# A change to a kernel

A Trainium2 kernel in Tile. Each change is traced through the code before it is run; then its result is given, and at the end why.

## The inputs

From the reference program:

~~~python
D_MODEL = 1024
BATCH = 1
SEQ = 1024
DEPTH = 1
DEC_BATCH = 8
DEC_SEQ = 8
PAST_LEN = 8192
PAGE_SIZE = 128
N_HEADS_A = 4
HEAD_K = 128
HEAD_V = 128
QK_W = N_HEADS_A * HEAD_K
WIDTH_A = N_HEADS_A * HEAD_V
QKV_W = 2 * QK_W + WIDTH_A
CONV_W = 4
CHUNK = 64
POOL_WINDOWS = (2, 4, 8, 16)
N_POOL_GROUPS = 4
POOL_GROUP = 128
WIDTH_B = N_POOL_GROUPS * POOL_GROUP
POOL_HIST = 15
D_FF = 4 * D_MODEL
EPS = 1e-6
IN_SPLITS = (QK_W, QK_W, WIDTH_A, WIDTH_A, N_HEADS_A, N_HEADS_A, WIDTH_B, D_MODEL, D_MODEL)
IN_W = 2 * QK_W + 2 * WIDTH_A + 2 * N_HEADS_A + WIDTH_B + 2 * D_MODEL
kernel_name = 'hybrid_gdn_pool_decoder_step'
_drawn_inputs = setup_inputs
def setup_inputs(seed: int = 0) -> dict:
    key = jax.random.key(seed)
    ks = jax.random.split(key, 24)
    f32 = jnp.float32
    def nrm(k, shape, scale):
        return jax.random.normal(k, shape, f32) * scale
    dt = jnp.exp(jax.random.uniform(ks[8], (DEPTH, N_HEADS_A), f32, math.log(1e-3), math.log(1e-1)))
    return {
        'x_prompt': nrm(ks[0], (BATCH, SEQ, D_MODEL), 1.0),
        'x_sample': nrm(ks[1], (DEC_BATCH, DEC_SEQ, D_MODEL), 1.0),
        'state_conv': nrm(ks[2], (DEPTH, DEC_BATCH, CONV_W - 1, QKV_W), 1.0),
        'state_pool': nrm(ks[3], (DEPTH, DEC_BATCH, POOL_HIST, WIDTH_B), 1.0),
        'state_ssm': nrm(ks[4], (DEPTH, DEC_BATCH, N_HEADS_A, HEAD_K, HEAD_V), 0.5),
        'w_in': nrm(ks[5], (DEPTH, D_MODEL, IN_W), D_MODEL ** -0.5),
        'w_conv': nrm(ks[6], (DEPTH, CONV_W, QKV_W), CONV_W ** -0.5),
        'a_log': jnp.log(jax.random.uniform(ks[7], (DEPTH, N_HEADS_A), f32, 1.0, 16.0)),
        'dt_bias': dt + jnp.log(-jnp.expm1(-dt)),
        'w_onorm': 1.0 + nrm(ks[9], (DEPTH, HEAD_V), 0.02),
        'w_pool_mix': nrm(ks[10], (DEPTH, N_POOL_GROUPS, POOL_GROUP, POOL_GROUP), POOL_GROUP ** -0.5),
        'pool_scale': 1.0 + nrm(ks[11], (DEPTH, WIDTH_B), 0.02),
        'w_a_out': nrm(ks[12], (DEPTH, WIDTH_A, D_MODEL), WIDTH_A ** -0.5),
        'w_b_out': nrm(ks[13], (DEPTH, WIDTH_B, D_MODEL), WIDTH_B ** -0.5),
        'w_o': nrm(ks[14], (DEPTH, D_MODEL, D_MODEL), D_MODEL ** -0.5),
        'g_attn': 1.0 + nrm(ks[15], (DEPTH, D_MODEL), 0.02),
        'g_mlp': 1.0 + nrm(ks[16], (DEPTH, D_MODEL), 0.02),
        'w_up': nrm(ks[17], (DEPTH, D_MODEL, D_FF), D_MODEL ** -0.5),
        'w_down': nrm(ks[18], (DEPTH, D_FF, D_MODEL), D_FF ** -0.5),
        'g_final': 1.0 + nrm(ks[19], (D_MODEL,), 0.02),
    }
def setup_inputs(seed=0):
    import zlib
    import numpy as np
    out = dict(_drawn_inputs(seed))
    spreads = {}
    factors = {'w_onorm': 8.0, 'pool_scale': 6.136, 'g_mlp': 3.396, 'g_final': 2.846}
    for name, (base, spread) in spreads.items():
        noise = np.random.default_rng([zlib.crc32(name.encode()), seed]).standard_normal(out[name].shape)
        drawn = base * np.exp(spread * noise) if base else spread * noise
        out[name] = jnp.asarray(drawn.astype(out[name].dtype))
    for name, factor in factors.items():
        out[name] = (out[name] * factor).astype(out[name].dtype)
    return out
~~~

## The kernel

This version passes the check below. Parts that the changes do not touch are left out, as marked.

~~~python
# ... lines 1 to 4 stand in the diff
import concourse.tile as tile
from concourse import mybir
F32 = mybir.dt.float32
F32R = mybir.dt.float32r
BF16 = mybir.dt.bfloat16
I32 = mybir.dt.int32
AF = mybir.ActivationFunctionType
ALU = mybir.AluOpType
PSUM = bass.MemoryType.PSUM
DRAM = bass.MemoryType.DRAM
P = 128
D = 1024
KD = D // P
NT = 1088
# ... lines 19 to 23 left out
EPS = 1e-6
WINS = (2, 4, 8, 16)
HIST = 15
CT, CB = 544, 272
G, ORDER = 8, (0, 3, 2, 1, 4, 5, 6)
# ... lines 29 to 34 left out
C_CNT = 1160
C_W = 1186
C_ID = C_W
def constants():
# ... lines 39 to 53 left out
    at = C_CNT
    for w in WINS:
        c[:, at:at + w - 1] = 1.0 / np.arange(1, w, dtype=np.float32)[None, :]
        at += w - 1
    return c
class Builder:
# ... lines 60 to 62 left out
    def name(self, s):
        self.n += 1
        return f"{s}_{self.n}"
    def tr(self, out, in_, k=P):
        self.nc.tensor.transpose(out=out, in_=in_, identity=self.ident[0:k, 0:k])
    def rsqrt(self, x, cols):
        v = self.nc.vector
        y = self.sm.tile([P, cols], F32, name=self.name("rs"), tag=f"rs{cols}", bufs=4)
        t = self.sm.tile([P, cols], F32, name=self.name("rt"), tag=f"rt{cols}", bufs=2)
        v.tensor_scalar(out=y.bitcast(I32), in0=x.bitcast(I32), scalar1=-0.5, scalar2=MAGIC,
                        op0=ALU.mult, op1=ALU.add)
        for _ in range(3):
            v.tensor_mul(t, y, y)
            v.scalar_tensor_tensor(out=t, in0=t, scalar=-0.5, in1=x, op0=ALU.mult, op1=ALU.mult)
            v.scalar_tensor_tensor(out=y, in0=t, scalar=1.5, in1=y, op0=ALU.add, op1=ALU.mult)
        return y
    def rsqrt1(self, y, s, scale, eps):
        v = self.nc.vector
        x, z, t = (self.sm.tile([P, 1], F32, name=self.name("r1"), tag=f"r1{i}", bufs=3)[0:s.shape[0], :] for i in range(3))
        v.tensor_scalar(out=x, in0=s, scalar1=scale, scalar2=eps, op0=ALU.mult, op1=ALU.add)
        v.tensor_scalar(out=y.bitcast(I32), in0=x.bitcast(I32), scalar1=-0.5, scalar2=MAGIC,
                        op0=ALU.mult, op1=ALU.add)
        v.tensor_scalar(out=z, in0=x, scalar1=-0.5, scalar2=None, op0=ALU.mult)
        for _ in range(3):
            v.scalar_tensor_tensor(out=t, in0=y, scalar=z, in1=y, op0=ALU.mult, op1=ALU.mult)
            v.scalar_tensor_tensor(out=y, in0=t, scalar=1.5, in1=y, op0=ALU.add, op1=ALU.mult)
# ... lines 89 to 97 left out
    def weights(self, src, kb, hi=None, lo=None, raw=None, pool=None, early=False):
# ... lines 99 to 101 left out
        if pool:
            hi, lo = self.big(F32R), self.big(F32R)
        elif hi is None:
            hi, lo = self.wtile("wh"), self.wtile("wl")
        hi, lo = hi[:, 0:D], lo[:, 0:D]
# ... lines 107 to 112 left out
    def wtile(self, tag):
# ... lines 114 to 116 left out
        return self.wp.tile([P, D], F32R, name=self.name(tag), tag=tag, bufs=2)
    def mm3(self, ps, wh, wl, xh, xl, first, last):
        mm = self.nc.tensor.matmul
        mm(ps, lhsT=wh, rhs=xh, start=first, stop=False)
        mm(ps, lhsT=wh, rhs=xl, start=False, stop=False)
        mm(ps, lhsT=wl, rhs=xh, start=False, stop=last)
# ... lines 123 to 130 left out
        ps = self.psmm()
# ... lines 132 to 139 left out
    def drain(self, steps):
        while True:
            try:
                next(steps)
            except StopIteration as e:
                return e.value
    def pump(self, pe, side=0):
        for q, ns in ((self.side, side), (self.bulk, pe)):
# ... lines 148 to 155 left out
    def finish_until(self, q, name):
        while any(n == name for n, _ in q):
# ... lines 158 to 162 left out
    def build(self):
        tc, nc = self.tc, self.nc
        with ExitStack() as ctx, ExitStack() as ctx2:
            self.cp = ctx.enter_context(tc.tile_pool(name="cp", bufs=1))
            self.sm = ctx.enter_context(tc.tile_pool(name="sm", bufs=1))
            self.wp = ctx.enter_context(tc.tile_pool(name="wp", bufs=1))
            self.st = ctx.enter_context(tc.tile_pool(name="st", bufs=1))
            self.dp = ctx.enter_context(tc.tile_pool(name="dp", bufs=1, space=DRAM))
            ctxp = ctx.enter_context(ExitStack())
            self.pm = ctxp.enter_context(tc.tile_pool(name="pm", bufs=1, space=PSUM))
            ctxh = ctx.enter_context(ExitStack())
            self.cq = ctxh.enter_context(tc.tile_pool(name="cq", bufs=1))
            self.hp = ctxh.enter_context(tc.tile_pool(name="hp", bufs=1))
            self.xT_d = self.dp.tile([KD, P, NT], F32, name="xT_d")
            self.x1_d = self.dp.tile([KD, P, NT], F32, name="x1_d")
            self.F_d = self.dp.tile([16, 7, P, CT], F32, name="F_d")
            self.on_d = self.dp.tile([H, P, NT], F32, name="on_d")
            self.ta_d = self.dp.tile([KD, P, NT], F32, name="ta_d")
            self.tb_d = self.dp.tile([KD, P, NT], F32, name="tb_d")
            self.tz_d = self.dp.tile([H, P, NT], F32, name="tz_d")
# ... lines 183 to 187 left out
            self.bulk, self.side, self.due = deque(), deque(), {}
            rp = ctx2.enter_context(tc.tile_pool(name="rp", bufs=1, reuse_waits="tile"))
            self.rp = rp
            with tc.tile_pool(name="p0", bufs=1, reuse_waits="tile") as self.p0:
                self.start()
            with tc.tile_pool(name="g", bufs=1, reuse_waits="tile") as self.g:
                cuts = (0,) + (2, 5, 9, 18)
                for h in range(H):
                    self.bulk.extend(("gate", self.gate(*f)) for f in fills[cuts[h]:cuts[h + 1]])
                    if h < H - 1:
                        self.bulk.append((h + 1, self.head(h + 1)))
# ... lines 199 to 203 left out
                for h in range(H):
                    self.finish_until(self.bulk, h)
                    self.finish_until(self.side, (h, 1))
                    qkv = self.qkv
                    self.pump(500, 0)
                    prep = self.prepare(h, qkv)
                    self.chain(h, *qkv[0:2], prep)
                while self.bulk or self.side:
# ... lines 212 to 241 stand in the diff
        nc, a = self.nc, self.a
        warm = self.p0.tile([P, 1], F32, name="warm")
        nc.vector.memset(warm, 0.0)
        nc.scalar.activation(out=warm, in_=warm, func=AF.Exp)
        self.xt, raws = [], []
# ... lines 247 to 250 left out
        for t in range(NCH):
            rows = P if t < 8 else 64
            x = self.p0.tile([P, D], F32, name=self.name("x"), tag="x", bufs=9)
            src = a["x_prompt"][0, t * P:(t + 1) * P, :] if t < 8 else a["x_sample"].rearrange("b t d -> (b t) d")
            nc.sync.dma_start(out=x[0:rows, :], in_=src)
            self.xt.append(x)
            for i in {2: (0, 1, 2)}.get(t, ()):
                raw = self.p0.tile([P, D], F32, name=self.name("raw"), tag="raw", bufs=3)
                nc.sync.dma_start(out=raw.rearrange("p (k c) -> p k c", k=KD),
                                  in_=self.w_in(i * 512).rearrange("(k p) c -> p k c", p=P))
                raws.append(raw)
        ps = self.psch()
        self.tr(ps[:, 0:8], vec[0:8, :], 8)
# ... lines 264 to 266 left out
        self.ss = self.sm.tile([P, NCH], F32, name="ss1")
        extra = [self.wp.tile([P, D], F32R, name=f"w{i}", tag="wr", bufs=2) for i in range(2)]
        self.first = [self.weights(None, KD, raw=raws[0], early=True), self.weights(None, KD, raw=raws[1], early=True),
                      self.weights(None, KD, raw=raws[2], hi=extra[0], lo=extra[1], early=True)]
        self.stats = [self.stats1(0)]
        self.norm1(0)
        self.bulk.append((0, self.head0(0)))
        for tb in range(1, 3):
            self.norm1(tb)
            self.finish_until(self.bulk, 0)
            self.bulk.append((0, self.head0(tb)))
        self.setup()
        self.finish_until(self.bulk, 0)
    def setup(self):
# ... lines 281 to 283 left out
        vec = self.p0.tile([P, D], F32, name="vecb", tag="x", bufs=9)[:, 0:P]
# ... lines 285 to 288 left out
        ps = self.psch()
        self.tr(ps[:, 0:61], vec[0:61, :], 61)
# ... lines 291 to 299 left out
        sc = [self.p0.tile([P, D], F32, name=f"sc{i}", tag="x", bufs=9) for i in range(2)]
# ... lines 301 to 303 left out
        sp = self.p0.tile([P, D], F32, name="sp", tag="x", bufs=9)[:, 0:512]
        nc.sync.dma_start(out=sp[0:120, :], in_=a["state_pool"].rearrange("o b t c -> (o b t) c"))
        self.scT = self.cq.tile([P, 12, 24], F32, name="scT")
        ps = self.psch()
        for m in range(12):
            self.tr(ps[:, m * 24:(m + 1) * 24], sc[m // 6][0:24, m % 6 * P:(m % 6 + 1) * P], 24)
        nc.vector.tensor_copy(self.scT.rearrange("p m t -> p (m t)"), ps[:, 0:288])
        self.spT = self.cq.tile([P, 4, 120], F32, name="spT")
        ps = self.psch()
        for m in range(4):
            self.tr(ps[:, m * 120:(m + 1) * 120], sp[0:120, m * P:(m + 1) * P], 120)
        nc.vector.tensor_copy(self.spT.rearrange("p m t -> p (m t)"), ps[:, 0:480])
        zero = self.p0.tile([P, D], F32, name="zero", tag="x", bufs=9)[:, 0:512]
# ... lines 317 to 323 left out
    def stats1(self, tb):
        nc, ss = self.nc, self.ss
        n = TBS[tb][1]
        tiles = self.tiles1(tb)
        rstd = self.sm.tile([P, 3], F32, name=self.name("rstd"), tag="rs3", bufs=4)
        for j, (t, rows) in enumerate(tiles):
            junk = self.p0.tile([P, D], BF16, name=self.name("junk"), tag="junk", bufs=1)
            nc.scalar.activation(out=junk[0:rows, :], in_=self.xt[t][0:rows, :], func=AF.Square,
                                 accum_out=ss[0:rows, t:t + 1])
            self.rsqrt1(rstd[0:rows, j:j + 1], ss[0:rows, t:t + 1], 1.0 / D, EPS)
        psr = self.psch()
        for j, (t, rows) in enumerate(tiles):
            self.tr(psr[:, j * P:j * P + rows], rstd[0:rows, j:j + 1].broadcast_to([rows, P]), rows)
        rbc = self.p0.tile([P, 384], F32, name=self.name("rbc"), tag="rbc", bufs=2)
        nc.scalar.copy(out=rbc[:, 0:n], in_=psr[:, 0:n])
        return rbc
    def norm1(self, tb):
        nc = self.nc
        t0, n = TBS[tb]
        tiles = self.tiles1(tb)
        hi = self.hp.tile([P, KD, n], F32R, name=self.name("hi"), tag=f"hi{tb}", bufs=1)
        lo = self.hp.tile([P, KD, n], F32R, name=self.name("lo"), tag=f"lo{tb}", bufs=1)
        self.act.append((hi, lo))
        rbc = self.stats[tb]
        for k in range(KD):
# ... lines 349 to 357 left out
            if k % 4 == 0:
                xs = self.p0.tile([P, 4, 384], F32, name=self.name("xs"), tag="xs", bufs=2)
# ... lines 360 to 369 left out
    def gates(self):
        nc, a, v = self.nc, self.a, self.nc.vector
        A = self.g.tile([P, 512], F32, name="ga_", tag="o", bufs=2)
        B = self.g.tile([P, 512], F32, name="gb_", tag="o", bufs=2)
# ... lines 374 to 378 left out
        nc.scalar.copy(out=w[:, :, 0:8], in_=raw)
# ... lines 380 to 388 left out
        ps = self.pstr()
        for c in range(NCH):
            rows = P if c < 8 else 64
# ... lines 392 to 429 left out
        ps = self.psch()
# ... lines 431 to 443 left out
        ps = self.psch()
# ... lines 445 to 451 left out
        ps = self.psch()
# ... lines 453 to 457 left out
    def projected(self, m, tag, w):
        R = self.rp.tile([P, 1115], F32, name=self.name("R"), tag=tag, bufs=2)
# ... lines 460 to 463 left out
    def keep(self, state, tb, ps):
        nc = self.nc
        _, R, Rs = state
# ... lines 467 to 533 left out
    def prepare(self, h, qkv):
# ... lines 535 to 538 left out
        rows = lambda t, w: t[0:P * 512].rearrange("(p c) -> p c", c=512)[:, 0:w]
# ... lines 540 to 573 left out
        for _ in zip(*grow):
            self.pump(600, 600)
        return out
    def gt(self, tag, nb, bufs=2):
# ... lines 578 to 583 left out
        ps = self.pstr()
# ... lines 585 to 589 left out
    def products(self, h, qT, kT, c0, nb):
# ... lines 591 to 597 left out
        sq = self.sm.tile([P, 2, nb], F32, name=self.name("sqk"), tag=f"sqk{nb}", bufs=2)
# ... lines 599 to 606 left out
        def squares(src, which):
# ... lines 608 to 610 left out
            for i in range(nb):
                junk = g.tile([P, P], BF16, name=self.name("jk"), tag="jk", bufs=1)
# ... lines 613 to 615 left out
        ps = squares(kT, 1)
# ... lines 617 to 640 left out
    def grow(self, N, T, U):
# ... lines 642 to 648 left out
        Z = self.gt("Z", nb)
        ps = self.pstr()
# ... lines 651 to 655 left out
        ps = self.pstr()
# ... lines 657 to 661 left out
        Z = self.gt("Z", nb)
        ps = self.pstr()
# ... lines 664 to 670 left out
        ps = self.pstr()
# ... lines 672 to 682 left out
        Z = self.gt("Z", nb)
        ps = self.pstr()
# ... lines 685 to 687 left out
        nc.scalar.copy(out=Z[64:P, 0:256], in_=ps[64:P, 0:256])
        yield
        ps = self.pstr()
# ... lines 691 to 695 left out
    def chain(self, h, qT, kT, prep):
# ... lines 697 to 701 left out
        S = None
        for r in prep[0:2]:
            c0, nb, kd, vs, qk, U, br2, rq = (r[k] for k in ("c0", "nb", "kd", "vs", "qk", "U", "br2", "rq"))
            o = g.tile([P, 512], F32, name=self.name("o"), tag="o", bufs=2)
            for i in range(nb):
# ... lines 707 to 734 left out
                S = Sn
# ... lines 736 to 746 left out
    def small(self, tag, bufs=2):
# ... lines 748 to 760 left out
        ps = self.pstr()
# ... lines 762 to 802 left out
    def normed(self, h, c0, nb, o, rq):
        nc, v, g = self.nc, self.nc.vector, self.g
        so = self.sm.tile([P, nb], F32, name=self.name("so"), tag=f"so{nb}", bufs=2)
        for i in range(nb):
            junk = g.tile([P, P], BF16, name=self.name("jo"), tag="jo", bufs=1)
# ... lines 808 to 817 left out
        ps = self.pstr()
# ... lines 819 to 848 left out
    def pool_branch(self):
# ... lines 850 to 861 left out
        for gi, win in reversed(list(enumerate(WINS))):
            cnt = C_CNT + sum(WINS[:gi]) - gi
            w = self.weights(self.w_in(2056 + gi * P), KD)
            A, B = self.big(), self.big()
# ... lines 866 to 869 left out
            for tb, (t0, n) in enumerate(TBS):
                ps = self.gemm(w, 0, self.hT, tb)
                np_ = min(n, NP - t0)
                nc.scalar.copy(out=A[:, HIST + t0:HIST + t0 + np_], in_=ps[:, 0:np_])
                if np_ < n:
                    nc.scalar.copy(out=As[:, :, HIST:23], in_=ps[:, np_:n].rearrange("p (b t) -> p b t", t=8))
                tick()
            nc.gpsimd.tensor_copy(pt[:, gi, 0:15], A[:, NP:NP + 15])
            nc.gpsimd.tensor_copy(pt[:, gi, 15:79].rearrange("p (b t) -> p b t", t=8), As[:, :, HIST:23])
            L = HIST + NP
            src, srcs, step = A, As, 1
            other, others = B, Bs
            Cc = self.big() if win > 2 else None
            Cs = self.mx.tile([P, 8, 23], F32, name=self.name("Cs"), tag="As", bufs=4) if win > 2 else None
            while step < win:
                lo = 2 * step - 1
                v.tensor_tensor(out=other[:, lo:L], in0=src[:, lo:L], in1=src[:, lo - step:L - step], op=ALU.add)
                v.tensor_tensor(out=others[:, :, lo:23], in0=srcs[:, :, lo:23], in1=srcs[:, :, lo - step:23 - step],
                                op=ALU.add)
                if src is A:
                    src, srcs, other, others = other, others, Cc, Cs
                else:
                    src, srcs, other, others = other, others, src, srcs
                step *= 2
            pl = self.big()
            v.scalar_tensor_tensor(out=pl[:, win - 1:NP], in0=src[:, HIST + win - 1:L], scalar=1.0 / win,
                                   in1=A[:, HIST + win - 1:L], op0=ALU.mult, op1=ALU.subtract)
            v.tensor_tensor(out=pl[:, 0:win - 1], in0=src[:, HIST:HIST + win - 1], in1=C[:, cnt:cnt + win - 1],
                            op=ALU.mult)
            v.tensor_tensor(out=pl[:, 0:win - 1], in0=pl[:, 0:win - 1], in1=A[:, HIST:HIST + win - 1],
                            op=ALU.subtract)
            v.scalar_tensor_tensor(out=pl[:, NP:NT].rearrange("p (b t) -> p b t", t=8), in0=srcs[:, :, HIST:23],
                                   scalar=1.0 / win, in1=As[:, :, HIST:23], op0=ALU.mult, op1=ALU.subtract)
            pend.append((ticks + 3, self.pool_mix(gi, wm, pl)))
# ... lines 904 to 906 left out
        for f in self.rest:
            for i, _ in enumerate(f):
# ... lines 909 to 912 left out
        t = self.big()
        ps = self.psch()
        for gi in range(4):
            self.tr(ps[0:79, gi * P:(gi + 1) * P], pt[:, gi, :])
# ... lines 917 to 920 left out
    def pool_mix(self, gi, wm, pl):
        nc, v = self.nc, self.nc.vector
        hi, lo = self.big(F32R), self.big(F32R)
        for tb, (t0, n) in enumerate(TBS):
            ps = self.psch()
            nc.tensor.matmul(ps[:, 0:n], lhsT=wm[:, gi * P:(gi + 1) * P], rhs=pl[:, t0:t0 + n], start=True, stop=True)
            nc.scalar.activation(out=hi[:, t0:t0 + n], in_=ps[:, 0:n], func=AF.Copy, scale=self.p_scale(gi))
            v.scalar_tensor_tensor(out=lo[:, t0:t0 + n], in0=ps[:, 0:n], scalar=self.p_scale(gi),
                                   in1=hi[:, t0:t0 + n].bitcast(F32), op0=ALU.mult, op1=ALU.subtract)
            if tb < 2:
                yield True
        self.ob[gi] = hi, lo
    def sub(self, tiles):
        return lambda k, tb: tuple(t[:, TBS[tb][0]:TBS[tb][0] + TBS[tb][1]] for t in tiles[k])
    def split(self, hi, lo, f, eng=None):
        self.nc.scalar.copy(out=hi, in_=f)
        (eng or self.nc.vector).tensor_tensor(out=lo, in0=f, in1=hi.bitcast(F32), op=ALU.subtract)
    def gate_z(self, h):
# ... lines 939 to 941 left out
        hi, lo = self.big(F32R), self.big(F32R)
        for tb, (t0, n) in enumerate(TBS):
            on, t = self.tmp(), self.tmp()
            nc.gpsimd.dma_start(out=on[:, 0:n], in_=self.on_d[h, :, t0:t0 + n])
            nc.gpsimd.dma_start(out=t[:, 0:n], in_=self.tz_d[h, :, t0:t0 + n])
            v.tensor_tensor(out=on[:, 0:n], in0=on[:, 0:n], in1=t[:, 0:n], op=ALU.mult)
            self.split(hi[:, t0:t0 + n], lo[:, t0:t0 + n], on[:, 0:n])
# ... lines 949 to 956 stand in the diff
                u = []
                for i, (x, d) in enumerate(((self.oa, self.ta_d), (self.ob, self.tb_d))):
                    wk = [t[:, 4 * i:4 * i + 4, :] for t in w]
                    t = self.tmp()
                    nc.sync.dma_start(out=t[:, 0:n], in_=d[m, :, t0:t0 + n])
                    ps = self.gemm(wk, 0, self.sub(x), tb, 4)
                    v.scalar_tensor_tensor(out=t[:, 0:n], in0=t[:, 0:n], scalar=1.0, in1=ps, op0=ALU.add, op1=ALU.mult)
                    u.append(t)
                v.tensor_tensor(out=u[0][:, 0:n], in0=u[0][:, 0:n], in1=u[1][:, 0:n], op=ALU.add)
                for c in range(2):
                    lo, hi = max(t0, c * CT), min(t0 + n, (c + 1) * CT)
                    if lo < hi:
# ... lines 969 to 974 stand in the diff
        self.npp = getattr(self, "npp", -1) + 1
        return self.pp(("b1", "b2", "b1", "b3")[self.npp % 4])
    def halves(self, t):
# ... lines 978 to 985 stand in the diff
        cols = slice(c * CT, (c + 1) * CT)
        for i in range(KD):
            kt, j = i // 2, i % 2
            m = kt + 4 * j
            w = self.weights(self.a["w_o"][0, :, m * P:(m + 1) * P], KD)
            x = self.tmp()
            nc.sync.dma_start(out=x, in_=self.xT_d[m, :, cols])
            ps = self.ppn()
            for b in range(2):
                for k in range(KD):
                    xh, xl = (t[:, k % 2, b * CB:(b + 1) * CB] for t in self.mg[c][k // 2])
                    self.mm3(ps[:, b, 0:CB], w[0][:, k, :], w[1][:, k, :], xh, xl, k == 0, k == KD - 1)
            if c == 1 and i in (1, 4):
                self.norm2(0, self.acc0, i == 4)
            v.scalar_tensor_tensor(out=self.halves(x), in0=ps[:, :, 0:CB], scalar=0.5, in1=self.halves(x),
                                   op0=ALU.mult, op1=ALU.add)
            nc.gpsimd.dma_start(out=self.x1_d[m, :, cols], in_=x)
            if j == 0:
                F = self.fp.tile([P, 7, CB], F32, name=self.name("F"), tag="F", bufs=1)
            nc.scalar.activation(out=F[:, 2 * j:2 * j + 2, :], in_=self.halves(x), func=AF.Copy, scale=self.g_mlp(m))
            if i == 0:
                nc.scalar.activation(out=acc, in_=x, func=AF.Square)
            else:
                t = self.tmp()
                nc.scalar.activation(out=t, in_=x, func=AF.Square)
                nc.gpsimd.tensor_tensor(out=acc, in0=acc, in1=t, op=ALU.add)
# ... lines 1012 to 1017 stand in the diff
                sub(4, 1, 0)
                sub(5, 3, 4)
                sub(1, 3, 1)
                sub(6, 2, 5)
                for q, s in enumerate((0, 2, 5, 4, 1, 3, 6)):
                    self.split(ops[q][0][:, kt, :], ops[q][1][:, kt, :], F[:, s, :])
        if c == 0:
            self.acc0 = acc
        else:
            self.acc1 = acc
    def norm2(self, c, acc, second):
        nc, v = self.nc, self.nc.vector
        cuts = [(b, j, min(P, CB - j * P)) for b in range(2) for j in range(3)]
# ... lines 1031 to 1037 stand in the diff
            for n, (b, j, rows) in enumerate(cuts):
                v.tensor_scalar(out=ss[0:rows, n:n + 1], in0=ps[0:rows, n:n + 1], scalar1=1.0 / D, scalar2=EPS,
# ... lines 1040 to 1046 stand in the diff
    def a_raw(self, i):
        if not hasattr(self, "raws"):
            self.raws, self.aops, self.ss_ = {}, {}, {}
        if i < 16 and i not in self.raws:
            tag = ("wr", "wl")[i % 2]
            self.raws[i] = [self.wp.tile([P, 4, 256], F32, name=self.name("raw"), tag=tag, bufs=2) for _ in range(2)]
            for j, t in enumerate(self.raws[i]):
                self.nc.sync.dma_start(out=t, in_=self.a["w_up"][0, j * 512:(j + 1) * 512, i * 256:(i + 1) * 256]
                                       .rearrange("(k p) c -> p k c", p=P))
    def a_op(self, i, q):
        if i >= 16:
            return
        nc, v = self.nc, self.nc.vector
        half = lambda t, n: t[:, :, n * P:(n + 1) * P]
        r0, r1 = self.raws[i]
        a11, a21, a12, a22 = half(r0, 0), half(r0, 1), half(r1, 0), half(r1, 1)
        if q == 2:
            self.ss_[i] = self.fp.tile([P, 3, 512], F32, name=self.name("S"), tag="F", bufs=1)
        S = [self.ss_[i][:, n, :].rearrange("p (k c) -> p k c", k=4) for n in range(3)] if q >= 2 else None
        if q == 2:
            v.tensor_tensor(out=S[0], in0=a21, in1=a22, op=ALU.add)
            v.tensor_tensor(out=S[1], in0=S[0], in1=a11, op=ALU.subtract)
        elif q == 4:
            v.tensor_tensor(out=S[2], in0=a11, in1=a21, op=ALU.subtract)
# ... lines 1071 to 1077 stand in the diff
    def product(self, i, q, ps, c, first):
        ah, al = self.aops[i, q]
        bh, bl = self.B[c][q]
        mm, out = self.nc.tensor.matmul, ps[:, c, 0:CB]
        for k in range(4):
# ... lines 1083 to 1085 left out
    def up_pair(self, i, cs, side):
        nc, v = self.nc, self.nc.vector
        sl = slice(cs[0], cs[-1] + 1)
        at = lambda t: self.halves(t)[:, sl, :]
        b1, b2, b3 = (self.pp(t) for t in ("b1", "b2", "b3"))
        c1, c16, c5, c167, h21 = (None,) * 5
        def run(q, ps, first):
            for c in cs:
                self.product(i, q, ps, c, first)
        def copied(ps, t=None):
            t = self.tmp() if t is None else t
            nc.scalar.copy(out=at(t), in_=ps[:, sl, 0:CB])
            return t
        def done(src, t, row, n):
            rb = self.rb.rearrange("p (c n t) -> p n c t", c=2, n=2)[:, n, sl, :]
            v.scalar_tensor_tensor(out=at(t), in0=src, scalar=0.0, in1=rb, op0=ALU.max, op1=ALU.mult)
            nc.scalar.activation(out=at(t), in_=at(t), func=AF.Square)
            if (row, n) != (0, 1):
                keep(t, (0, 1, 5)[row + n])
        def keep(t, q):
            nc.sync.dma_start(out=self.F_d[i, q].rearrange("p (c t) -> p c t", c=2)[:, sl, :], in_=at(t))
        def less(o, a, b, q):
            nc.gpsimd.tensor_tensor(out=at(o), in0=at(a), in1=at(b), op=ALU.subtract)
            keep(o, q)
# ... lines 1110 to 1167 stand in the diff
                if g and n == 0:
# ... lines 1169 to 1199 stand in the diff
            _, _, f, args = self.ev.pop(0)
# ... lines 1201 to 1209 stand in the diff
        for j in range(2):
            src = self.a["w_down"][0, g * 512:(g + 1) * 512, pp * 512:(pp + 1) * 512]
            self.nc.sync.dma_start(out=r[j].rearrange("p (k c) -> p k c", k=2),
                                   in_=src.rearrange("(k j p) c -> j p k c", j=2, p=P)[j])
        self.raws[g, pp, "d"] = [[t.rearrange("p (n i c) -> p i n c", i=2, c=P)[:, i] for t in r] for i in range(2)]
    def da_sum(self, g, pp, q):
        po = self.nc.gpsimd
        (a11, a12), (a21, a22) = self.raws[g, pp, "d"]
        if (g, pp) not in self.ss_:
            if (g, pp) == (0, 0):
# ... lines 1220 to 1226 stand in the diff
        if q == 3:
            po.tensor_tensor(out=S[0], in0=a21, in1=a22, op=ALU.add)
        elif q == 2:
            po.tensor_tensor(out=S[1], in0=S[0], in1=a11, op=ALU.subtract)
        elif q == 4:
            po.tensor_tensor(out=S[2], in0=a11, in1=a21, op=ALU.subtract)
        elif q == 5:
            po.tensor_tensor(out=S[3], in0=a12, in1=S[1], op=ALU.subtract)
# ... lines 1235 to 1253 stand in the diff
        xv = lambda i, n: self.xs[pp, i, c][:, :, n * CB:(n + 1) * CB]
        def run(q, ps, first):
            for j, g in enumerate(gs):
                ah, al = self.aops[g, pp, q]
                bh, bl = (t.rearrange("p (k t) -> p k t", k=2) for t in self.bops[g, c, q])
                for p in range(2):
                    for k in range(2):
                        for n, (l, r) in enumerate(((ah, bh), (ah, bl), (al, bh))):
                            nc.tensor.matmul(ps[:, p, 0:CB], lhsT=l[:, k, p, :], rhs=r[:, k, :],
                                             start=first and j + k + n == 0,
                                             stop=j == len(gs) - 1 and k == 1 and n == 2, skip_group_check=not first)
        def copied(ps):
            t = self.halves(self.tmp())
            nc.scalar.copy(out=t, in_=ps[:, :, 0:CB])
# ... lines 1268 to 1297 stand in the diff
            def side():
                self.t += len(gs)
                self.events(self.t)
                if todo:
# ... lines 1302 to 1341 stand in the diff
            nc.sync.dma_start(out=self.o["y_prompt"][0, t0:t0 + n, :], in_=y[0:n, :])
        if n < rows:
            nc.sync.dma_start(out=self.o["y_sample"].rearrange("b t d -> (b t) d")[t0 + n - NP:t0 + rows - NP, :],
                              in_=y[n:rows, :])
_INS = ["x_prompt", "x_sample", "state_conv", "state_pool", "state_ssm", "w_in", "w_conv", "a_log", "dt_bias",
# ... lines 1347 to 1351 left out
def kernel(**inputs):
    import concourse.bacc as bacc
    from concourse.bass_utils import run_bass_kernel_spmd
# ... lines 1355 to 1363 left out
    return tuple(r.results[0][f"out_{n}_dram"] for n, _ in _OUTS)
~~~

## The check

Each version is built for the chip and then run in the instruction-level simulator with its race detector on. The run must end, and the outputs must be finite and agree with the reference within bounds. A version can fail by a data race, a semaphore race, a deadlock, NaN or inf, wrong values, a read of memory that it has not written, or a refusal by the build. The simulator fills memory that was never written with NaN and refuses most reads of bytes that still belong to an earlier tile. Tile gives a tile its slot at its first write; tiles of one tag take their slots in the order in which the code first writes them, while other ready work may be reordered; a deadlock over slots is found when the kernel is built.

## Change 1, to the kernel above

~~~diff
--- before.py
+++ after.py
@@ -1,4 +1,5 @@
 from collections import deque
+from heapq import heappop, heappush
 from contextlib import ExitStack
 import numpy as np
 import concourse.bass as bass
@@ -212,30 +213,31 @@
                     self.pump(1e4, 1e4)
                 self.rest = [self.gate(*f) for f in fills[cuts[H]:]]
             ctx2.close()
-            right = lambda nm: ctx.enter_context(tc.tile_pool(name=nm, bufs=1, side="right", reuse_waits="tile"))
-            self.X = right("X")
+            right = lambda nm, to: to.enter_context(tc.tile_pool(name=nm, bufs=1, side="right", reuse_waits="tile"))
+            ctxx = ExitStack()
+            self.X = right("X", ctxx)
             with tc.tile_pool(name="mx", bufs=1, side="right", reuse_waits="tile") as self.mx:
                 self.pool_branch()
                 ctxh.close()
-                self.Ya = ctx.enter_context(tc.tile_pool(name="Ya", bufs=1, reuse_waits="tile"))
-                self.Yb = ctx.enter_context(tc.tile_pool(name="Yb", bufs=1, reuse_waits="tile"))
+                self.Y = ctx.enter_context(tc.tile_pool(name="Y", bufs=1, reuse_waits="tile"))
                 self.outs()
             del self.mx
             ctxp.close()
+            ctxx.close()
+            self.X = right("Z", ctx)
+            self.places = ([(-300, ("Y", n)) for n in (16, 17)] + [(-290, ("X", n)) for n in range(18)]
+                           + [(-270 + n // 8, ("Y", n)) for n in range(16)])
             with tc.tile_pool(name="pu", bufs=1, space=PSUM, reuse_waits="tile") as self.pu:
-                self.fp = right("fp")
+                self.fp = right("fp", ctx)
                 self.rb = self.fp.tile([P, NT], F32, name="rb")
                 self.B = []
                 self.project(0)
                 self.project(1)
-                self.up_all()
-                self.down_all()
+                with tc.manual_schedule():
+                    self.up_all()
+                    self.down_all()
     def big(self, dt=F32):
         return self.X.tile([P, NT], dt, name=self.name("big"), tag="big", bufs=18)
-    def bigy(self, dt=F32, b=False):
-        if b:
-            return self.Yb.tile([P, NT], dt, name=self.name("bigyb"), tag="bigyb", bufs=8)
-        return self.Ya.tile([P, NT], dt, name=self.name("bigy"), tag="bigy", bufs=10)
     def tmp(self):
         return self.st.tile([P, 544], F32, name=self.name("tmp"), tag="tmp", bufs=5)
     def start(self):
@@ -949,8 +951,8 @@
         self.oa.append((hi, lo))
     def outs(self):
         nc, v = self.nc, self.nc.vector
-        self.mg = [[tuple(self.bigy(F32R, not c).rearrange("p (m t) -> p m t", m=2) for _ in range(2)) for _ in range(4)]
-                   for c in range(2)]
+        y = [self.place(("Y", n), F32R).rearrange("p (m t) -> p m t", m=2) for n in range(16)]
+        self.mg = [[(y[8 * c + 2 * k], y[8 * c + 2 * k + 1]) for k in range(4)] for c in range(2)]
         for m in range(KD):
             w = self.weights([self.a[k][0, :, m * P:(m + 1) * P] for k in ("w_a_out", "w_b_out")], KD)
             for tb, (t0, n) in enumerate(TBS):
@@ -969,6 +971,13 @@
                         g = self.mg[c][m // 2]
                         at = slice(lo - c * CT, hi - c * CT)
                         self.split(g[0][:, m % 2, at], g[1][:, m % 2, at], u[0][:, lo - t0:hi - t0])
+    def place(self, at, dt):
+        pool, n = at
+        return {"X": self.X, "Y": self.Y}[pool].tile([P, NT], dt, name=self.name("z"), tag=f"z{n}", bufs=1)
+    def slot(self, until, dt=F32R):
+        at = heappop(self.places)[1]
+        heappush(self.places, (until, at))
+        return self.place(at, dt)
     def pp(self, tag="b1"):
         return self.pu.tile([P, 2, 512], F32, name=self.name("pp"), tag=tag, bufs={"b1": 2}.get(tag, 1))
     def ppn(self):
@@ -978,8 +987,7 @@
         return t.rearrange("p (b t) -> p b t", b=2)
     def project(self, c):
         nc, v = self.nc, self.nc.vector
-        home = lambda q: self.big(F32R) if c == 0 or q < 2 else self.bigy(F32R, q < 6)
-        ops = [tuple(home(q).rearrange("p (k t) -> p k t", k=4) for _ in range(2)) for q in range(7)]
+        ops = [tuple(self.slot(2 * q - 12).rearrange("p (k t) -> p k t", k=4) for _ in range(2)) for q in range(7)]
         self.B.append(ops)
         home = (self.fp, "tq") if c == 0 else (self.st, "acc")
         acc = home[0].tile([P, CT], F32, name=self.name("acc"), tag=home[1], bufs=1)
@@ -1012,6 +1020,7 @@
             if j == 1:
                 if i == KD - 1 and c == 1:
                     self.a_raw(0)
+                    self.a_raw(1)
                     self.a_op(0, 0)
                     self.a_op(0, 1)
                 sub = lambda o, a, b: v.tensor_tensor(out=F[:, o, :], in0=F[:, a, :], in1=F[:, b, :], op=ALU.subtract)
@@ -1031,7 +1040,7 @@
         if not second:
             ss = self.sm.tile([P, 6], F32, name=self.name("ss2"), tag="ms6", bufs=2)
             v.memset(ss, 1.0)
-            ps = self.ppn()[:, 0, :]
+            ps = self.pp()[:, 0, :]
             for n, (b, j, rows) in enumerate(cuts):
                 nc.tensor.matmul(ps[0:rows, n:n + 1], lhsT=acc[:, b * CB + j * P:b * CB + j * P + rows],
                                  rhs=self.one, start=True, stop=True)
@@ -1040,7 +1049,7 @@
                                 op0=ALU.mult, op1=ALU.add)
             self.rstd2 = self.rsqrt(ss, 6)
             return
-        ps = self.ppn()
+        ps = self.pp()
         for n, (b, j, rows) in enumerate(cuts):
             self.tr(ps[:, b, j * P:j * P + rows], self.rstd2[0:rows, n:n + 1].broadcast_to([rows, P]), rows)
         nc.scalar.copy(out=self.halves(self.rb[:, c * CT:(c + 1) * CT]), in_=ps[:, :, 0:CB])
@@ -1071,7 +1080,7 @@
         elif q == 5:
             v.tensor_tensor(out=S[1], in0=a12, in1=S[1], op=ALU.subtract)
         src = (a11, a12, S and S[1], S and S[0], S and S[2], S and S[1], a22)[q]
-        t = self.bigy(F32R)
+        t = self.slot(q - 216 if i == 0 else 14 * (i - 16) + 2 * q + 2)
         hi, lo = (t[:, n * 512:(n + 1) * 512].rearrange("p (k c) -> p k c", k=4) for n in range(2))
         self.split(hi, lo, src)
         self.aops[i, q] = hi, lo
@@ -1110,58 +1119,64 @@
         def plus(ps, t):
             v.tensor_tensor(out=at(t), in0=at(t), in1=ps, op=ALU.add)
         run(0, b1, True)
+        side(0)
         c1 = copied(b1, self.fp.tile([P, CT], F32, name=self.name("tq"), tag="tq", bufs=1))
-        side(0)
         run(1, b2, True)
+        side(1)
         plus(b2[:, sl, 0:CB], c1)
         done(at(c1), c1, 0, 0)
-        side(1)
         run(2, b1, False)
+        side(2)
         c16 = copied(b1)
-        side(2)
         run(3, b3, True)
+        side(3)
         c5 = copied(b3)
-        side(3)
         run(4, b1, False)
+        side(4)
         c167 = copied(b1)
         plus(at(c167), c5)
         done(at(c5), c5, 1, 1)
-        side(4)
         run(5, b3, False)
+        side(5)
         plus(b3[:, sl, 0:CB], c16)
         done(at(c16), c16, 0, 1)
         t2, t4 = (self.wp.tile([P, D], F32, name=self.name("t24"), tag="wh", bufs=2)[:, 0:CT] for _ in range(2))
         less(c167, c16, c1, 3)
         less(c16, c5, c16, 4)
         less(t2, c5, c167, 2)
-        side(5)
         run(6, b1, False)
+        side(6)
         h21 = self.tmp()
         done(b1[:, sl, 0:CB], h21, 1, 0)
         less(t4, h21, t2, 6)
-        side(6)
     def up_all(self):
         def first(q):
+            self.t += 1
             if q + 2 < 7:
                 self.a_op(0, q + 2)
-            if q == 0:
-                self.a_raw(1)
             if q in (1, 4):
                 self.norm2(1, self.acc1, q == 4)
+        def second(q):
+            self.t += 1
+            if q == 0:
+                self.a_raw(2)
+            self.a_op(1, q)
+        self.t = -224
         self.up_pair(0, (0,), first)
-        self.up_pair(0, (1,), lambda q: self.a_op(1, q))
+        self.up_pair(0, (1,), second)
         for i in range(1, 16):
             def side(q):
+                self.t += 2
                 if q == 0:
-                    self.a_raw(i + 1)
+                    self.a_raw(i + 2)
                 self.a_op(i + 1, q)
                 if i == 14 and q == 3:
                     self.plan_down()
                 elif i == 15:
-                    self.events(2 * q - 12)
+                    self.events(self.t)
             self.up_pair(i, (0, 1), side)
     def plan_down(self):
-        self.steps, self.t = [], 0
+        self.steps = []
         for g in range(G):
             order = [(0, 0), (0, 1), (1, 1), (1, 0)]
             for n, (c, pp) in enumerate(order if g % 2 == 0 else [(1 - c, pp) for c, pp in order]):
@@ -1169,31 +1184,34 @@
                     self.steps[-1][0].append(g)
                 else:
                     self.steps.append(([g], c, pp))
-        use, t = {}, 0
+        use, self.until, t = {}, {}, 0
         for gs, c, pp in self.steps:
             for n, q in enumerate(ORDER):
                 for j, g in enumerate(gs):
-                    use.setdefault(("A", g, pp, q), t + n * len(gs) + j)
-                    use.setdefault(("B", g, c, q), t + n * len(gs) + j)
+                    for k in (("A", g, pp, q), ("B", g, c, q)):
+                        use.setdefault(k, t + n * len(gs) + j)
+                        self.until[k] = t + n * len(gs) + j + 1
             t += 7 * len(gs)
         self.end, self.bops, self.ev = t, {}, []
         at = lambda t, f, *args: self.ev.append((t, len(self.ev), f, args))
         for (kind, g, n, q), u in use.items():
             if kind == "B":
                 at(u - 13, self.db_load, g, n, q)
-                at(u - 5, self.db_op, g, n, q)
+                at(u - 6, self.db_op, g, n, q)
+                at(u - 5, self.low, "B", g, n, q)
             else:
                 u = 2 * u - 8 if (g, n) == (0, 0) else u
                 if q == 0:
-                    at(u - 16, self.da_raw, g, n)
+                    at(u - 20, self.da_raw, g, n)
                 if 2 <= q < 6:
-                    at(max(u - 9, -12), self.da_sum, g, n, q)
-                at(u - 5, self.da_op, g, n, q)
+                    at(max(u - 10, -12), self.da_sum, g, n, q)
+                at(u - 6, self.da_op, g, n, q)
+                at(u - 5, self.low, "A", g, n, q)
         for n, (pp, c) in enumerate(((0, 0), (1, 0), (1, 1), (0, 1))):
             at(7 * n - 8, self.x_load, pp, c)
         at(self.end - 40, self.g_load)
         self.ev.sort(key=lambda e: e[:2])
-        self.xs, self.ys = {}, {}
+        self.xs, self.ys, self.lows = {}, {}, {}
         self.events(-15)
     def events(self, t):
         while self.ev and self.ev[0][0] <= t:
@@ -1201,9 +1219,9 @@
             f(*args)
     def x_load(self, pp, c):
         for i in range(2):
-            x = self.xs[pp, i, c] = self.bigy(b=True).rearrange("q (p t) -> q p t", p=2)
+            x = self.xs[pp, i, c] = self.slot(1e6, F32).rearrange("q (p t) -> q p t", p=2)
             for p in range(2):
-                self.nc.scalar.dma_start(out=x[:, p, :], in_=self.x1_d[4 * pp + 2 * p + i, :, c * CT:(c + 1) * CT])
+                self.nc.sync.dma_start(out=x[:, p, :], in_=self.x1_d[4 * pp + 2 * p + i, :, c * CT:(c + 1) * CT])
     def da_raw(self, g, pp):
         tag = ("wr", "wl")[pp]
         r = [self.wp.tile([P, D], F32, name=self.name("raw"), tag=tag, bufs=2) for _ in range(2)]
@@ -1220,7 +1238,8 @@
                 t = self.fp.tile([P, 3, 512], F32, name=self.name("S"), tag="F", bufs=1)
                 S = [t[:, n, :] for n in (0, 1, 2, 1)]
             else:
-                t, u = (self.wp.tile([P, D], F32, name=self.name("S"), tag="wh", bufs=2) for _ in range(2))
+                t, u = (self.slot(9, F32) if g == 0 else
+                        self.wp.tile([P, D], F32, name=self.name("S"), tag="wh", bufs=2) for _ in range(2))
                 S = [z[:, n * 512:(n + 1) * 512] for z in (t, u) for n in range(2)]
             self.ss_[g, pp] = [s.rearrange("p (n c) -> p n c", c=P) for s in S]
         S = self.ss_[g, pp]
@@ -1235,19 +1254,25 @@
     def da_op(self, g, pp, q):
         (a11, a12), (a21, a22) = self.raws[g, pp, "d"]
         S = self.ss_.get((g, pp), (None,) * 4)
-        t = self.big(F32R) if pp else self.bigy(F32R)
+        t = self.slot(self.until["A", g, pp, q])
         hi, lo = (t[:, n * 512:(n + 1) * 512].rearrange("p (n c) -> p n c", c=P) for n in range(2))
-        self.split(hi, lo, (a11, a12, S[1], S[0], S[2], S[3], a22)[q])
+        f = (a11, a12, S[1], S[0], S[2], S[3], a22)[q]
+        self.nc.scalar.copy(out=hi, in_=f)
+        self.lows["A", g, pp, q] = hi, lo, f
         self.aops[g, pp, q] = [t.rearrange("p (k b) c -> p k b c", k=2) for t in (hi, lo)]
     def db_load(self, g, c, q):
-        t = self.big(F32R)
+        t = self.slot(self.until["B", g, c, q])
         hi, lo = (t[:, n * CT:(n + 1) * CT] for n in range(2))
         self.nc.sync.dma_start(out=lo.bitcast(F32).rearrange("p (k t) -> p k t", k=2),
                                in_=self.F_d[2 * g:2 * g + 2, q, :, c * CB:(c + 1) * CB].rearrange("k p t -> p k t"))
         self.bops[g, c, q] = hi, lo
     def db_op(self, g, c, q):
         hi, lo = self.bops[g, c, q]
-        self.split(hi, lo, lo.bitcast(F32))
+        self.nc.scalar.copy(out=hi, in_=lo.bitcast(F32))
+        self.lows["B", g, c, q] = hi, lo, lo.bitcast(F32)
+    def low(self, *k):
+        hi, lo, f = self.lows.pop(k)
+        self.nc.vector.tensor_tensor(out=lo, in0=f, in1=hi.bitcast(F32), op=ALU.subtract)
     def down_step(self, gs, c, pp, side):
         nc, v, po = self.nc, self.nc.vector, self.nc.gpsimd
         b1, b2, b3 = (self.pp(t) for t in ("b1", "b2", "b3"))
@@ -1268,30 +1293,15 @@
             return t
         def add(x, t, eng):
             eng.tensor_tensor(out=x, in0=x, in1=t, op=ALU.add)
-        run(0, b1, True)
-        c1 = copied(b1)
-        add(xv(0, 0), c1, po)
-        side()
-        run(3, b3, True)
-        add(xv(1, 1), b3[:, :, 0:CB], v)
-        side()
-        run(2, b1, False)
-        c16 = copied(b1)
-        add(xv(0, 1), c16, po)
-        side()
-        run(1, b2, True)
-        add(xv(0, 0), b2[:, :, 0:CB], v)
-        side()
-        run(4, b1, False)
-        c167 = copied(b1)
-        add(xv(1, 1), c167, po)
-        side()
-        run(5, b3, False)
-        add(xv(0, 1), b3[:, :, 0:CB], v)
-        side()
-        run(6, b1, False)
-        add(xv(1, 0), b1[:, :, 0:CB], v)
-        side()
+        for q in ORDER:
+            b = {0: b1, 3: b3, 2: b1, 1: b2, 4: b1, 5: b3, 6: b1}[q]
+            run(q, b, q in (0, 1, 3))
+            side()
+            if q in (0, 2, 4):
+                x = xv(*{0: (0, 0), 2: (0, 1), 4: (1, 1)}[q])
+                add(x, copied(b), po)
+            else:
+                add(xv(*{3: (1, 1), 1: (0, 0), 5: (0, 1), 6: (1, 0)}[q]), b[:, :, 0:CB], v)
     def down_all(self):
         todo = []
         for n, (gs, c, pp) in enumerate(self.steps):
@@ -1302,40 +1312,61 @@
                     todo.pop(0)()
             self.down_step(gs, c, pp, side)
             if n == len(self.steps) - 3:
-                todo.extend(lambda j=j, c=c, s=s: self.last_half(c, j, s) for j in range(5) for s in range(2))
+                self.outputs(c)
+                todo.extend(lambda j=j, c=c: self.last_tile(c, j, (0, 1)) for j in range(5))
+                todo.append(lambda c=c: self.last_rstd(c))
             elif n == len(self.steps) - 2:
-                todo.extend(lambda j=j, c=c: self.last_half(c, j, 1) for j in range(5))
+                self.outputs(c)
+                todo.extend(lambda j=j, c=c: (self.last_tile(c, j, (1,)), self.last_out(1 - c, j)) for j in range(5))
         for f in todo:
             f()
         for j in range(5):
-            self.last_half(c, j, 0)
+            self.last_tile(c, j, (0,))
+        self.last_rstd(c)
+        for j in range(5):
+            self.last_out(c, j)
     def g_load(self):
-        self.gf = self.big()[:, 0:D]
+        self.gf = self.slot(1e6, F32)[:, 0:D]
         self.nc.gpsimd.dma_start(out=self.gf, in_=self.a["g_final"].unsqueeze(0).broadcast_to([P, D]))
-    def last_half(self, c, j, s):
+    def outputs(self, c):
+        sq = self.sm.tile([P, 2, 6], F32, name=self.name("sqf"), tag="sqf", bufs=2)
+        self.nc.vector.memset(sq, 0.5)
+        self.ys[c] = sq, [self.slot(1e6, F32)[:, 0:D] for _ in range(5)], {}
+    def last_tile(self, c, j, halves):
         nc, v = self.nc, self.nc.vector
+        sq, y, held = self.ys[c]
         rows = min(P, CT - j * P)
-        if (c, j) not in self.ys:
-            sq = self.sm.tile([P, 2], F32, name=self.name("sqf"), tag="sqf", bufs=6)
-            self.ys[c, j] = self.big()[0:rows, 0:D], sq[0:rows, :]
-        y, sq = self.ys[c, j]
-        half = slice(s * 512, (s + 1) * 512)
-        ps = self.ppn()[0:rows, 0, :] if c == 0 and s == 0 else self.pp()[0:rows, 0, :]
-        for m in range(4):
-            self.tr(ps[:, m * P:(m + 1) * P], self.xs[s, m % 2, c][:, m // 2, j * P:j * P + rows])
-        junk = self.tmp()[0:rows, 0:512]
-        nc.scalar.activation(out=junk, in_=ps, func=AF.Square, accum_out=sq[:, s:s + 1])
-        done = (c, j, "half") in self.ys
-        self.ys[c, j, "half"] = True
-        if not done:
-            v.tensor_tensor(out=y[:, half], in0=ps, in1=self.gf[0:rows, half], op=ALU.mult)
-            return
-        ms, rstd = (self.sm.tile([P, 1], F32, name=self.name(t), tag=t, bufs=2)[0:rows, :] for t in ("msf", "rsf"))
-        v.tensor_tensor(out=ms, in0=sq[:, 0:1], in1=sq[:, 1:2], op=ALU.add)
-        self.rsqrt1(rstd, ms, 1.0 / D, EPS)
-        other = slice((1 - s) * 512, (2 - s) * 512)
-        nc.scalar.activation(out=y[:, other], in_=y[:, other], func=AF.Copy, scale=rstd)
-        v.scalar_tensor_tensor(out=y[:, half], in0=ps, scalar=rstd, in1=self.gf[0:rows, half], op0=ALU.mult, op1=ALU.mult)
+        if len(halves) == 2 or j % 2 == 0:
+            self.pair = self.pp() if halves != (0,) or j != 2 else self.pp("b2")
+        for s in halves:
+            ps = self.pair[0:rows, s if len(halves) == 2 else j % 2, :]
+            for m in range(4):
+                self.tr(ps[:, m * P:(m + 1) * P], self.xs[s, m % 2, c][:, m // 2, j * P:j * P + rows])
+        for s in halves:
+            ps = self.pair[0:rows, s if len(halves) == 2 else j % 2, :]
+            junk = self.tmp()[0:rows, 0:512]
+            nc.scalar.activation(out=junk, in_=ps, func=AF.Square, accum_out=sq[0:rows, s, j:j + 1])
+            half = slice(s * 512, (s + 1) * 512)
+            if halves == (0,):
+                held[j] = ps
+            else:
+                v.tensor_tensor(out=y[j][0:rows, half], in0=ps, in1=self.gf[0:rows, half], op=ALU.mult)
+    def last_rstd(self, c):
+        v, sq = self.nc.vector, self.ys[c][0]
+        x = self.sm.tile([P, 6], F32, name=self.name("msf"), tag="ms6", bufs=2)
+        v.tensor_tensor(out=x, in0=sq[:, 0, :], in1=sq[:, 1, :], op=ALU.add)
+        v.tensor_scalar(out=x, in0=x, scalar1=1.0 / D, scalar2=EPS, op0=ALU.mult, op1=ALU.add)
+        self.ys[c, "rstd"] = self.rsqrt(x, 6)
+    def last_out(self, c, j):
+        nc, v = self.nc, self.nc.vector
+        _, ys, held = self.ys[c]
+        rows = min(P, CT - j * P)
+        y, rstd = ys[j][0:rows, :], self.ys[c, "rstd"][0:rows, j:j + 1]
+        todo = slice(512, D) if held else slice(0, D)
+        nc.scalar.activation(out=y[:, todo], in_=y[:, todo], func=AF.Copy, scale=rstd)
+        if held:
+            v.scalar_tensor_tensor(out=y[:, 0:512], in0=held[j], scalar=rstd, in1=self.gf[0:rows, 0:512],
+                                   op0=ALU.mult, op1=ALU.mult)
         t0 = c * CT + j * P
         n = max(0, min(rows, NP - t0))
         if n:
~~~

### Trace

1. The hunks in order.
- Imports gain `heappop, heappush`.
- `build`: X gets its own stack `ctxx` and is closed. Ya/Yb become Y. Pool Z takes X's side. `self.places` lists 36 slots. `manual_schedule` wraps up and down.
- `big` stays and `bigy` goes.
- `outs`: `mg` sits in Y z0..z15. `place` and `slot` are new.
- `project`: operands come from `slot(2q-12)`, and `a_raw(1)` moves earlier.
- `norm2`: uses tag b1 directly.
- `a_op`: takes a slot with a time.
- `up_pair`: each `side(q)` runs before the PSUM readers.
- `up_all`: has a clock from -224, and raws load one step earlier.
- `plan_down` and events: `until`, `low`, shifted times.
- `x_load` moves to the sync queue. `da_sum` uses slots for (0, 1). `da_op`/`db_op` split into copy and `low`.
- `down_step` becomes a loop. `down_all` and the output functions are rewritten.

2. Pools. Y holds 18 tiles of 4352 bytes, as Ya and Yb did (10+8). Z holds 18, as X did. The reshaped `sm` tag `sqf` is a few dozen bytes a tile. Z opens after X closes, and `oa`, `ob` in X are last read in `outs`, which is traced before `ctxx.close()`. Space does not grow noticeably.

3. Heap start. The list is ascending, hence a valid heap: Y16, Y17, X0..17, Y0..7 (-270), Y8..15 (-269). `project(0)` pops 14: Y16, Y17, X0..11. `project(1)` pops X12..17, Y0..7. Does that overwrite `mg`? `mg[0]` is Y0..7, read only by `project(0)`, already traced. `a_op(0, 0)` pops Y8, part of `mg[1]`, but it is called at `i == KD - 1` after that trip's `mm3` calls. Closed.

4. Up clock. `first` adds 7 and `second` 7 to -224, giving -210. Then i=1..15 adds 14 each: 0 at the end. At side(q) of pair i the clock is 14(i-16)+2q+2, exactly the `until` of `a_op(i,q)`, and that side follows `run(q)`. For i=0 the second pass gives q-216, also matching. `a_op(1,0)` takes Y15; `a_op(1,1)` at -215 takes `a_op(0,0)`'s slot, until -216. `a_op(2,0)` at -208 takes the one with until -210. B slots carry 2q-12, the clock after `run(q)` of i=15. No early reuse.

5. Raws. `a_raw(i + 2)` at q=0 of pair i reuses the tag of raw(i), whose last reader `a_op(i,6)` ran in pair i-1. `a_raw(2)` in `second(0)` follows all `a_op(0,·)`. `a_raw(1)` reuses "wl" after the last trip's matmuls. Fine.

6. `up_pair` order. `run(2,b1,False)` still follows `c1 = copied(b1, ...)`. `done` for c=1 needs `rb`, whose second half `norm2(1, ..., True)` writes in the first pass at q=4. `norm2`'s b1 has two buffers; in the first pass one is held by the pair, and the other by an earlier projection tile or by `norm2`'s own earlier tile, whose readers are already traced.

7. Down events. Steps number 25, `end` 224. For (0,0), `S[3]` aliases `S[1]`: does `da_sum` q=5 overwrite what the deferred `low` q=2 reads? u=-4, so low is at -9; the q=5 sum is at 2·5-8-10=-8. The sort puts low first. For (1,0) then (1,1) on "wh": the first tile is last touched at 22 and rewritten at 26; the second is read by low at 27 and rewritten at 29. Raws: (1,0)'s last low is at 29, `da_raw(2,0)` at 30. (0,1)'s slots until 9: last low is at 7.

8. Slot supply early. At clock -12 demand is 4 against 6 free; at -8, 12 against 16; at 0, 20 against 36. At 7: A(0,0) 7, B(0,0) 7, A(0,1) 7, B(0,1) 7, x 6, S 2 = 36, exactly full. B(0,0) starts freeing at 8, and the next request is at 9. It holds.

9. Steady state, period 28, the peak where the merged step ends: A 14, B 14, x 8 = 36. Full again, and it fits. At the end, `g_load` at 184 adds one permanent slot. At 203: A(7,0) 7, A(7,1) 7, B(7,1) 7, B(7,0) 7, x 8, g 1 = 37. One short. The 203 events that take a slot are `da_op` A(7,1,6), inserted first, which takes the last free slot, then `db_load(7,0,6)`, which pops the smallest `until`, 204: B(7,1,0), still to be read by `run(0)` of the step at 203.

10. Does that lock or corrupt? The new tile has the same tag with `bufs=1`, so its DMA must wait for the old tile's release, which depends on all accessors; no data is overwritten. The DMA is on the sync queue and waits for PE's next `run(0)`. That run needs A(7,1,0) and B(7,1,0), ready since `low` at 198, and a b1 buffer whose readers are earlier. PE waits on nothing behind that DMA. `db_op(7,0,6)` on ACT comes at 210, after PE's run. The sync queue afterwards carries only output stores. Engines have separate instruction streams that meet only at semaphores, as the Trainium skill's architecture overview says. So there is no cycle between queues. The open point is whether `manual_schedule` requires one global order over slots; the lines shown do not say.

11. Outputs. At 210 five slots are added: 21 + 9 + 5 = 35. At 217: 14 + 9 + 10 = 33. Both fit.

12. `down_step` flags: `first` is true for q 0, 3, 1, as before, and each copy precedes the next run into the same bank. Outputs: c=1 finishes at step 22, and its five tiles and `last_rstd` fill six of step 23's seven sides, so `last_out(1)` in step 24 has `rstd`. `held` for c=0 lies in b1, b2 and b1: five banks, with nothing allocated after. `sq` is memset to 0.5, so unused rows and column 5 stay finite. DVE reads one PSUM tensor per instruction here. PE, ACT and DVE share the pair's banks; the PSUM page of the Trainium skill calls an overlap there an error, and the tracker orders same-bank accesses within a tile.

13. Forecast. Lifetimes agree with the clock everywhere except one overbooked slot at 203, the riskiest access. It closes because `db_load` waits on the sync queue for matmuls that do not depend on it. A build that demands a global order would report a slot deadlock there; that remains the main risk. A pass is more likely.

Verdict before the run: it passes the check (chance of passing: 66 in 100).

### Result

The version passed the check. It also gave the right result on a Trainium2 chip.

## Why change 1 passed

A near version deadlocked:

~~~text
DeadlockException: Deadlock detected!
Tile z_1914_12815 (needed by I-12816, InstTensorCopy from kernel.py::1259) is waiting for a slot of tag 'z16' of pool 'Z' (bufs=1); all of that tag's slots are held by z_1501_8505.
Tile z_1912_12808 (needed by I-12809, InstDMACopy from kernel.py::1224) is waiting for a slot of tag 'z2' of pool 'Z' (bufs=1); all of that tag's slots are held by z_1435_7912.
If the tiles on a line above must be live at the same time, raise bufs= for their tag or give some of them another tag.
  line 1391, in kernel: with tile.TileContext(nc) as tc:
~~~

From that version to this one:

~~~diff
--- before.py
+++ after.py
@@ -1177,5 +1177,5 @@
             self.up_pair(i, (0, 1), side)
     def plan_down(self):
-        self.steps, self.t = [], 0
+        self.steps = []
         for g in range(G):
             order = [(0, 0), (0, 1), (1, 1), (1, 0)]
@@ -1239,5 +1239,6 @@
                 S = [t[:, n, :] for n in (0, 1, 2, 1)]
             else:
-                t, u = (self.wp.tile([P, D], F32, name=self.name("S"), tag="wh", bufs=2) for _ in range(2))
+                t, u = (self.slot(9, F32) if g == 0 else
+                        self.wp.tile([P, D], F32, name=self.name("S"), tag="wh", bufs=2) for _ in range(2))
                 S = [z[:, n * 512:(n + 1) * 512] for z in (t, u) for n in range(2)]
             self.ss_[g, pp] = [s.rearrange("p (n c) -> p n c", c=P) for s in S]
~~~

The risk is the clock. `heappop(self.places)` hands out the slot with the smallest `until`, which is safe only if `self.t` counts on one scale through both phases. `self.t = -224` and the increments 7, 7 and 15 times 14 bring it to 0 where `down_all` starts. In pair 15, `self.events(self.t)` therefore runs at -12, -10, ..., 0, and B's slots carry the matching `2 * q - 12`.

The near version's `self.steps, self.t = [], 0` resets the clock at i = 14, q = 3, where it should read -20. Side 0 of pair 15 then runs at 8 instead of -12. It makes every request up to 8, which is 34 slots (A 14, B 14, x 6), with 6 free.

The message fits. By pop order z2 and z16 likely belong to q = 2 of `project(0)` and `project(1)`, read by `run(2, b1, False)` of pair 15. The ACT copy in `da_op` waits for z16 and stands before `c1 = copied(b1, ...)`. `run(2, ...)` writes b1 after that copy, so neither proceeds. The `x_load` DMA waits likewise for z2. The slot rule is Tile's, shown by the message; the order comes from the code.

The second hunk likely closes another cycle, on "wh": `da_sum` would take it at -2, before `t2, t4`. Not run.

The trace in hindsight. The forecast was right. Step 4 decided it: the clock reaches 0, and B's 2q-12 equals the clock after `run(q)` of pair 15. Step 8 supplies the matching counts (4 of 6, 12 of 16, 20 of 36, 36 of 36).

Recounted: 25 steps, end 224, 36 places, 37 tiles wanted at 203, then 35 and 33.

Step 1 leaves out that `plan_down` no longer sets `self.t`, the first of the two hunks that separate this version from the near one, and the one that the message bears on. Step 7 checks the (0, 1) sums' slots without asking what "wh" would have done.

The doubt left in steps 10 and 13, whether the overbooked slot at 203 makes the build report a deadlock, is settled: the build accepted it and the run ended. Step 10 rested that point on unknown builder behaviour.

To carry over. Where slots are chosen at trace time from a planned clock, check that the clock is continuous across phases and has reached the chosen slot's release time at every request, or, as at 203, that the wait for it closes no cycle. One reset can put a copy that waits for a slot ahead, on its own queue, of a copy that the slot's last reader needs.
